# A change to a kernel

A Trainium2 kernel in Tile. Each change is traced through the code before it is run; then its result is given, and at the end why.

## The inputs

From the reference program:

~~~python
D_MODEL = 1024
BATCH = 1
SEQ = 256
DEPTH = 2
N_MEM = 256
N_A_LAYERS = DEPTH // 2
N_B_LAYERS = DEPTH - N_A_LAYERS
QBLOCK = 128
TOK_HEADS = 12
HEAD_DIM = 64
MEM_HEADS = 4
MEM_HEAD_DIM = 64
TOK_WIDTH = TOK_HEADS * HEAD_DIM
MEM_WIDTH = MEM_HEADS * MEM_HEAD_DIM
MIX_WIDTH = TOK_WIDTH + MEM_WIDTH
MLA_Q_RANK = 256
MLA_KV_RANK = 128
MLA_NOPE = 64
MLA_ROPE = 32
MLA_V = HEAD_DIM
ROPE_THETA = 10000.0
MLA_IN = MLA_Q_RANK + MLA_KV_RANK + MLA_ROPE + MEM_WIDTH
NSA_GROUPS = 2
NSA_HPG = TOK_HEADS // NSA_GROUPS
NSA_BRANCHES = 3
CMP_LEN = 32
CMP_STRIDE = 16
CMP_HIDDEN = 256
SEL_LEN = 64
SEL_TOPK = 16
WINDOW = 512
NSA_IN = TOK_WIDTH + TOK_HEADS * NSA_BRANCHES + MEM_WIDTH
NSA_KV = NSA_BRANCHES * 2 * NSA_GROUPS * HEAD_DIM
D_FF = 2816
DN_ALPHA = (2 * DEPTH) ** 0.25
DN_BETA = (8 * DEPTH) ** -0.25
LN_EPS = 1e-5
RMS_EPS = 1e-6
NEG = -1e30
FORCE_BONUS = 1e4
N_MIXERS = 2
N_A_LAYERS_2 = (DEPTH + N_MIXERS - 1) // N_MIXERS
N_B_LAYERS_2 = DEPTH // N_MIXERS
def setup_inputs(seed=0):
    out = dict(first_inputs(seed))
    for name, value in second_inputs(seed + 1).items():
        if name != "x":
            out[name + "_2"] = value
    return out
def setup_inputs(seed=0):
    import zlib
    import numpy as np
    out = dict(_drawn_inputs(seed))
    spreads = {}
    factors = {'mla_q_norm_g': 8.0,
     'mla_kv_norm_g': 8.0,
     'cmp_pos': 3.388,
     'cmp_b1': 8.0,
     'norm_g_2': 3.07,
     'hg_norm_g_2': 8.0,
     'lru_b_a_2': 50.492,
     'lru_b_x_2': 36.223,
     'final_g_2': 8.694,
     'lru_conv_b_2': 3.328}
    for name, (base, spread) in spreads.items():
        noise = np.random.default_rng([zlib.crc32(name.encode()), seed]).standard_normal(out[name].shape)
        drawn = base * np.exp(spread * noise) if base else spread * noise
        out[name] = __import__('jax').numpy.asarray(drawn.astype(out[name].dtype))
    for name, factor in factors.items():
        out[name] = (out[name] * factor).astype(out[name].dtype)
    return out
~~~

## The kernel

This version passes the check below. Parts that the changes do not touch are left out, as marked.

~~~python
import math
from collections import deque
from contextlib import ExitStack, contextmanager
import numpy as np
import concourse.bass as bass
import concourse.tile as tile
from concourse import mybir
F32 = mybir.dt.float32
F32R = mybir.dt.float32r
BF16 = mybir.dt.bfloat16
U32 = mybir.dt.uint32
AF = mybir.ActivationFunctionType
ALU = mybir.AluOpType
AX = mybir.AxisListType
PSUM = bass.MemoryType.PSUM
D = 1024
T = 256
# ... lines 18 to 21 left out
NEXP = 128
# ... lines 23 to 34 left out
CST_PARTS = (("ident", 128), ("iota", 128), ("dist", 256), ("causal", 256), ("cos", 256), ("sin", 256),
# ... lines 36 to 53 left out
def shape_constants():
# ... lines 55 to 60 left out
    put("iota", np.tile(np.arange(128), (128, 1)))
# ... lines 62 to 92 left out
def layout(x):
    a = {}
    a["cst"] = shape_constants()
    a["vec"] = np.concatenate([x[k].reshape(-1, 128).T for k, _ in VEC_PARTS], axis=1)
# ... lines 97 to 144 left out
    ga = np.stack([x["lru_w_a_2"][0], x["lru_w_x_2"][0]])
    a["lrug"] = ga.reshape(2, 2, 4, 2, 128, 2, 128).transpose(2, 1, 4, 0, 5, 3, 6)
# ... lines 147 to 152 left out
class Kernel:
    def __init__(self, ctx, tc, A, out):
        self.tc, self.nc, self.A, self.out = tc, tc.nc, A, out
        nc = self.nc
        self.cp = ctx.enter_context(tc.tile_pool(name="cst", bufs=1))
# ... lines 158 to 164 left out
        self.lo_pat = "VP"
# ... lines 166 to 174 left out
        self.X = self.cp.tile([128, KT, T], F32, name="X")
# ... lines 176 to 188 left out
    def constants(self, phases, bp):
        self.nc.sync.dma_start(self.VEC, self.A["vec"])
        self.ident = self.load_const("ident")
        self.iota = self.load_const("iota")
# ... lines 193 to 216 left out
    def lo_engine(self):
# ... lines 218 to 220 left out
        e = self.lo_pat[self.lo_n % len(self.lo_pat)]
        self.lo_n += 1
        return self.nc.vector if e == "V" else self.nc.gpsimd
    def split(self, src, hi, lo, eng=None):
        e = self.hi_pat[self.hi_n % len(self.hi_pat)]
        self.hi_n += 1
        if e == "V":
            self.nc.vector.tensor_copy(hi, src)
        else:
            self.nc.scalar.activation(hi, src, AF.Copy)
        (eng or self.lo_engine()).tensor_tensor(lo, src, hi, op=ALU.subtract)
# ... lines 232 to 250 left out
    def wload(self, src, shape, pool=None):
        r = self.shaped((pool or self.slot("raw")).tile([128, 1024], F32, name="raw", tag="raw"), shape)
        self.nc.sync.dma_start(r, src)
        return r
    def wsplit(self, src, shape):
        raw = self.wload(src, shape)
# ... lines 257 to 266 left out
    def linear(self, out, wsrc, kt, xin, chunk=8):
# ... lines 268 to 270 left out
        while k0 < kt:
# ... lines 272 to 277 left out
            elif self.fresh == "banks":
# ... lines 279 to 286 left out
    def emit(main, side=(), rate=1.0):
        steps = (x for g in side for x in g)
        due = 0.0
        for _ in main:
            due += rate
            while due >= 1.0:
# ... lines 293 to 299 left out
    def fill(self, n, after):
        self.due += n
        while self.due >= 1.0:
            self.due -= 1.0
            if self.fills:
                self.fills.popleft()(after)
    def drain_fills(self):
        while self.fills:
            self.fills.popleft()(self.X[:, 0, 0:1])
    def start(self, weights):
# ... lines 310 to 313 left out
        for ks in parts:
            nc.sync.dma_start(self.X[:, ks], self.A["xT"][:, ks])
            if weights:
                nc.sync.dma_start(raw[:, ks], self.A["gu"][0, 0, 0][:, ks])
        for ks in parts:
            for k in (ks.start, ks.start + 1):
                self.split(self.X[:, k], self.XH[:, k], self.XL[:, k])
            if weights:
                self.split(raw[:, ks], hi[:, ks], lo[:, ks])
        if weights:
            self.first = (hi, lo)
            self.fresh = "channels"
    def rstd(self, var, eps, r):
        nc = self.nc
        nc.scalar.activation(r, var, AF.Sqrt, bias=eps)
        nc.vector.reciprocal(r, r)
# ... lines 330 to 333 left out
    def resid_sum(self, pool, k, ps, apart):
        nc = self.nc
        X = self.X
        nc.vector.scalar_tensor_tensor(X[:, k], X[:, k], ALPHA, ps, op0=ALU.mult, op1=ALU.add)
        if k == 0:
            self.S = [pool.tile([128, T], F32, name="S", tag="S", bufs=1)]
        elif k == 1:
            nc.vector.tensor_add(self.S[0], X[:, 0], X[:, 1])
        elif k == KT - 1 and apart:
            self.S.append(X[:, k])
        else:
            nc.vector.tensor_add(self.S[0], self.S[0], X[:, k])
    def layer_norm(self, pool, l, n, mid=(), then=None):
        nc, X = self.nc, self.X
# ... lines 348 to 358 left out
        for q in range(4):
            xs = X[:, 2 * q:2 * q + 2]
            nc.vector.tensor_sub(xs, xs, mu[:, None, :].to_broadcast([128, 2, T]))
# ... lines 362 to 386 left out
        for k in range(KT):
            nc.vector.scalar_tensor_tensor(X[:, k], X[:, k], vec("ln_g", k), r, op0=ALU.mult, op1=ALU.mult)
            if not then:
                nc.scalar.activation(self.XH[:, k], X[:, k], AF.Identity, bias=vec("ln_b", k))
# ... lines 391 to 394 left out
        for k in range(KT):
            nc.vector.scalar_tensor_tensor(self.XL[:, k], X[:, k], vec("ln_b", k), self.XH[:, k],
                                           op0=ALU.add, op1=ALU.subtract)
            nc.scalar.activation(X[:, k], X[:, k], AF.Identity, bias=vec("ln_b", k))
    def ffn(self, l, i, side=(), steps=0, mid=(), then=None):
        nc, tc = self.nc, self.tc
        li = 2 * l + i
        with self.stream(4, 3), tc.tile_pool(name="ffn", bufs=2) as pool:
# ... lines 403 to 405 left out
            self.begin(pool, [gu[li, j, s] for j in range(3) for s in range(2)])
            def body():
# ... lines 408 to 429 left out
                for k in range(KT):
# ... lines 431 to 433 left out
                    if k < 5:
                        self.fill(0.97, self.X[:, k, 0:1])
# ... lines 436 to 439 left out
    def softmax(self, pool, parts, scale, guard, gate=None):
# ... lines 441 to 444 left out
        z, P = (x[:, n] for x in self.zp)
        st = pool.tile([128, 3, m], F32, name="st", tag="st", bufs=4)
        at = 0
        for i, (sc, bias, n) in enumerate(parts):
# ... lines 449 to 451 left out
            nc.scalar.activation(P[:, cs], z[:, cs], AF.Exp, scale=-1.0, bias=st[:, 0, i:i + 1],
# ... lines 453 to 456 left out
        nc.vector.reciprocal(st[:, 2], st[:, 1])
        if gate is not None:
            nc.vector.tensor_tensor(st[:, 2], st[:, 2], gate, op=ALU.mult)
        at = 0
        for i, (sc, bias, n) in enumerate(parts):
            cs = slice(at, at + n)
            nc.vector.tensor_scalar(P[:, cs], P[:, cs], st[:, 2, i:i + 1], None, op0=ALU.mult)
            at += n
        return P
    def causal_pt(self, pool, score, bias, scale, gate=None):
# ... lines 467 to 470 left out
        P = self.softmax(pool, ((sc[:, :128], bias[:, 128:], 128), (sc[:, 128:384], bias, 256)), scale, True, gate)
        pt = self.ps("ax", 2)
        for b in range(3):
            bs = slice(b * 128, b * 128 + 128)
            nc.tensor.transpose(pt[:, bs], P[:, bs], self.ident)
        PT = pool.tile([128, 384], F32, name="PT", tag="PT", bufs=3)
        nc.scalar.activation(PT, pt[:, :384], AF.Copy)
# ... lines 478 to 486 left out
    def mem_keys(self, l):
# ... lines 488 to 490 left out
        for j in range(2):
            p = self.ps("ax")
            self.linear(p[:, :T], self.A["memk"][l, j], KT, self.mem)
            for i in range(2):
                bs = slice(64 * i, 64 * i + 64)
                nc.scalar.activation(km[bs, 2 * j + i], p[bs, :T], AF.Copy)
            yield
    def natural(self, wsrc, x, store):
# ... lines 499 to 512 left out
        nc.scalar.activation(store.rearrange("p a b -> p (a b)"), p, AF.Copy)
    def mem_values(self, l):
        return self.natural(self.A["memv"][l], self.mem, self.memkv[l][1])
    def mem_attention(self, pool, l, qm, mixout):
        nc = self.nc
        km, vm = self.memkv[l]
        for h in range(4):
# ... lines 520 to 525 left out
            P = self.softmax(pool, [(sc[:, a * T:a * T + T], self.zero[:, :T], T) for a in range(2)], 0.125, False)
            pt = self.ps("ax", 2)
            for a in range(2):
                for m in range(2):
                    nc.tensor.transpose(pt[:, m * T + a * 128:m * T + a * 128 + 128],
                                        P[:, a * T + m * 128:a * T + m * 128 + 128], self.ident)
            PT = pool.tile([128, 512], F32, name="PM", tag="PM", bufs=2)
            nc.scalar.activation(PT, pt, AF.Copy)
# ... lines 534 to 539 left out
    def split_ps(self, p, hi, lo):
        self.nc.scalar.activation(hi, p, AF.Copy)
        self.nc.vector.tensor_tensor(lo, p, hi, op=ALU.subtract)
    def mix_start(self, l, mix):
        self.l, self.mix = l, mix
        self.ob = self.ps("ax", 3)
        self.zp = [self.cp.tile([128, 4, 512], F32, name=n, tag=t) for n, t in (("z", "XH"), ("P", "XL"))]
# ... lines 547 to 554 left out
    def project_out(self, i):
# ... lines 556 to 562 left out
        for b in range(4):
# ... lines 564 to 567 left out
            if t == KT - 1:
                X = self.X[:, 2 * b:2 * b + 2]
                self.nc.vector.scalar_tensor_tensor(X, X, ALPHA, self.acc[b].rearrange("p (k t) -> p k t", t=T),
                                                    op0=ALU.mult, op1=ALU.add)
    def mix_end(self, pool, mid=(), then=None):
        self.input_tiles()
        self.S = [self.X[:, k] for k in range(8)]
        self.layer_norm(pool, self.l, 1, mid, then)
    def rms_lat(self, pool, src, gains, n, ones, nh, nl):
        nc = self.nc
        ms = self.ps("ax")[:, :T]
        for i in range(n):
            sq = pool.tile([128, T], F32, name="sql", tag="sql", bufs=2)
            nc.scalar.activation(sq, src[:, i], AF.Square)
            nc.tensor.matmul(ms, ones, sq, start=i == 0, stop=i == n - 1)
        r = self.rstd(ms, self.eps6, self.RS2)
        for i in range(n):
            nc.vector.scalar_tensor_tensor(src[:, i], src[:, i], gains[:, i:i + 1], r, op0=ALU.mult, op1=ALU.mult)
            self.split(src[:, i], nh[:, i], nl[:, i])
# ... lines 587 to 593 left out
    def mla(self, l, mid=()):
        nc, tc, A = self.nc, self.tc, self.A
        with self.stream(2, 2), tc.tile_pool(name="mla", bufs=1) as pool:
# ... lines 597 to 610 left out
            nc.scalar.activation(ckv[:, 0], p[:, :T], AF.Copy)
# ... lines 612 to 615 left out
            for i in range(2):
                nc.scalar.activation(cq[:, i], p[:, i * T:(i + 1) * T], AF.Copy)
# ... lines 618 to 625 left out
            nc.scalar.activation(qm.rearrange("p a b -> p (a b)"), p, AF.Copy)
            nc.vector.tensor_copy(kt[64:96], kr[64:96, None, :].to_broadcast([32, 12, T]))
# ... lines 628 to 633 left out
            for i in range(3):
# ... lines 635 to 638 left out
                for b in range(2):
                    nc.scalar.activation(kt[0:64, 4 * i + b:4 * i + b + 3:2],
                                         p[64 * b:64 * b + 64].rearrange("p (j t) -> p j t", t=T), AF.Copy)
            hi, lo = self.wsplit(A["ukv"][:, 768:], (768,))
            for a in range(2):
                ts = slice(a * 128, a * 128 + 128)
                for c in range(2):
# ... lines 646 to 651 left out
                    nc.scalar.activation(v[:, a, cs], p[:, :384], AF.Copy)
            for c in range(3):
# ... lines 654 to 666 left out
                for b in range(2):
                    nc.scalar.activation(qt[0:64, 4 * c + b:4 * c + b + 3:2],
                                         ps[0][64 * b:64 * b + 64].rearrange("p (j t) -> p j t", t=T), AF.Copy)
# ... lines 670 to 673 left out
            for h in range(12):
# ... lines 675 to 684 left out
                if h % 2 == 1:
# ... lines 686 to 688 left out
                    done.append(i)
# ... lines 690 to 693 left out
    def nsa_kv(self, pool, tp):
# ... lines 695 to 704 left out
        for j in range(2):
            zz = tp.tile([128, 2, T + 16], F32, name="zz", tag="zz", bufs=1)
            for g in range(2):
                p = self.ps("ax")
                self.linear(p[:, :T], A["nsak"][2 * j + g], KT, self.xin)
                nc.scalar.activation(zz[0:64, g, :T], p[0:64, :T], AF.Copy)
                nc.scalar.activation(zz[64:128, g, 0:T - 1], p[64:128, 1:T], AF.Copy)
                yield
            blk = tp.tile([128, 16, 2, 15], F32, name="blk", tag="blk", bufs=1)
            for g in range(2):
                for hh in range(2):
                    s = zz[:, g, hh * 16:hh * 16 + 240].rearrange("p (n l two) -> p l n two", l=8, two=2)
                    pos = csm[:, 16 * j + 8 * hh:16 * j + 8 * hh + 8]
                    nc.vector.tensor_tensor(blk[:, 8 * hh:8 * hh + 8, g], s[:, :, :, 0],
                                            pos[:, :, None].to_broadcast([128, 8, 15]), op=ALU.add)
# ... lines 720 to 733 left out
            nc.scalar.activation(raw[:30], ph[:30, :256], AF.Copy)
            hid = tp.tile([128, 2, 30], F32, name="hid", tag="hid", bufs=2)
            for m in range(2):
                p = self.ps("ax")
                nc.tensor.transpose(p[:, :30], raw[:30, m * 128:m * 128 + 128], self.ident[:30, :30])
                nc.scalar.activation(hid[:, m], p[:, :30], AF.Gelu_apprx_tanh, bias=self.vec("cmp_b1", 2 * j + m))
# ... lines 740 to 742 left out
            if j == 0:
# ... lines 744 to 747 left out
                for g in range(2):
                    gs = slice(64 * g, 64 * g + 64)
                    nc.scalar.activation(kc[gs, g, :15], p[gs, :15], AF.Copy)
            else:
# ... lines 752 to 756 left out
                for r in range(4):
                    rs = slice(32 * r, 32 * r + 15)
                    nc.scalar.activation(vc[rs], p[rs, :128].rearrange("p (g d) -> p g d", d=64), AF.Copy)
        for b in range(2):
            p = self.ps("ax")
            self.linear(p[:, :T], A["nsak"][4 + b], KT, self.xin)
            for g in range(2):
                gs = slice(64 * g, 64 * g + 64)
                nc.scalar.activation(kk[gs, b, g], p[gs, :T], AF.Copy)
# ... lines 766 to 768 left out
    def nsa(self, l):
        nc, tc, A = self.nc, self.tc, self.A
        kk, vv, kc, vc = self.nsakv
        with self.stream(2, 2), tc.tile_pool(name="nsa", bufs=1) as pool:
# ... lines 773 to 777 left out
            gate = pool.tile([128, 2, 36], F32, name="gate")
            for a in range(2):
                p = self.ps("ax")
                for k in range(KT):
                    nc.tensor.matmul(p[:, :36], self.X[:, k, a * 128:a * 128 + 128], wg[:, k],
                                     start=k == 0, stop=k == KT - 1)
                nc.scalar.activation(gate[:, a], p[:, :36], AF.Sigmoid)
            q = pool.tile([128, 8, T], F32, name="q")
            for i in range(4):
# ... lines 787 to 789 left out
                nc.scalar.activation(q[:, 2 * i:2 * i + 2].rearrange("p a b -> p (a b)"), p, AF.Copy)
# ... lines 791 to 795 left out
            for a in range(2):
# ... lines 797 to 806 left out
                nc.vector.tensor_reduce(mx[:, :, 0], zc, axis=AX.X, op=ALU.max)
                nc.vector.tensor_tensor(zc, zc, mx[:, :, 0:1].to_broadcast([128, 12, 15]), op=ALU.subtract)
                nc.scalar.activation(zc, zc, AF.Exp, scale=0.125)
                cm = cmask[:, 15 * a:15 * a + 15]
                nc.vector.tensor_tensor(zc, zc, cm[:, None, :].to_broadcast([128, 12, 15]), op=ALU.mult)
                nc.vector.tensor_reduce(mx[:, :, 0], zc, axis=AX.X, op=ALU.add)
                nc.vector.tensor_scalar(mx[:, :, 0], mx[:, :, 0], 1e-30, None, op0=ALU.max)
                nc.vector.reciprocal(mx[:, :, 1], mx[:, :, 0])
                g0 = gate[:, a].rearrange("p (h b) -> p h b", b=3)[:, :, 0]
# ... lines 816 to 818 left out
                nc.vector.tensor_tensor(Pc[:, :, :15], zc, mx[:, :, 1:2].to_broadcast([128, 12, 15]), op=ALU.mult)
# ... lines 820 to 824 left out
                nc.scalar.activation(PcT[:, :, a * 128:a * 128 + 128],
                                     pt[:, :384].rearrange("p (a b) -> p a b", b=128), AF.Copy)
# ... lines 827 to 829 left out
            for i in range(6):
                o = self.mixed()
                for g in range(2):
# ... lines 833 to 837 left out
                    for b in range(2):
# ... lines 839 to 841 left out
                        PT = self.causal_pt(pool, score, bias, 0.125, gate[:, :, 3 * h + 1 + b])
# ... lines 843 to 849 left out
                done.append(i)
# ... lines 851 to 854 left out
    def plan_ada(self, pool):
# ... lines 856 to 866 left out
        for l in range(2):
            for j in range(48):
                self.fills.append(lambda after, l=l, j=j: one(l, j, after))
# ... lines 870 to 879 left out
    def raw_start(self, pend):
# ... lines 881 to 890 left out
        self.add = add
# ... lines 892 to 900 left out
        nc.vector.tensor_tensor(self.XLc[:, :, T:], cols, self.XHc[:, :, T:], op=ALU.subtract)
    def raw_hi(self, k):
        self.nc.scalar.activation(self.XH[:, k], self.X[:, k], AF.Copy, scale=self.raw_gain[:, k:k + 1])
    def raw_lo(self, k):
        self.nc.vector.scalar_tensor_tensor(self.XL[:, k], self.X[:, k], self.raw_gain[:, k:k + 1], self.XH[:, k],
                                            op0=ALU.mult, op1=ALU.subtract)
    def begin(self, pool, srcs, hm=None, norm=True):
        if not self.pend:
            return
        kind = self.pend[0]
        if kind == "ln":
            hm = self.X
        elif hm is None:
            hm = pool.tile([128, KT, T], F32, name="hm", tag="hm", bufs=1)
        self.fresh = "banks"
        self.calm = 2
        for n, src in enumerate(srcs):
            if n == 2:
                self.stat()
            if norm and n == len(srcs) - 1:
                self.norm_x(hm)
            p = self.ps(("mm", "ax")[n % 2])[:, :T + 2]
            self.linear(p, src, KT, (self.XHc, self.XLc))
            self.raws.append(p)
        if not srcs:
            self.stat()
            self.norm_x(hm)
        if norm:
            self.norm_split(hm)
        self.pend = None
# ... lines 931 to 934 left out
    def norm_x(self, hm):
        for k in range(KT):
            self.nc.vector.scalar_tensor_tensor(hm[:, k], self.X[:, k], self.gain[:, k:k + 1], self.RS,
                                                op0=ALU.mult, op1=ALU.mult)
        self.fresh = "channels"
    def norm_split(self, hm):
        nc = self.nc
        for k in range(KT):
            add = self.add[:, k:k + 1]
            nc.scalar.activation(self.XH[:, k], hm[:, k], AF.Identity, bias=add)
            nc.vector.scalar_tensor_tensor(self.XL[:, k], hm[:, k], add, self.XH[:, k], op0=ALU.add, op1=ALU.subtract)
        if hm is self.X:
            self.adds.extend((k, self.add[:, k:k + 1]) for k in range(KT))
        self.fresh = "channels"
    def add_later(self, n=KT):
        for _ in range(min(n, len(self.adds))):
            k, add = self.adds.popleft()
            self.nc.scalar.activation(self.X[:, k], self.X[:, k], AF.Identity, bias=add)
    def begin_mod(self, pool, l, i, srcs, hm=None, norm=True):
# ... lines 954 to 959 left out
        self.begin(pool, srcs, hm, norm)
    def product(self, wsrc, pool, tmp=None):
# ... lines 962 to 966 left out
        p = self.raws.popleft()
# ... lines 968 to 979 left out
    def rms_sum(self, pool, gains=None):
        nc, X = self.nc, self.X
        shift, self.shift = self.shift, None
        S = self.RS
        for k in range(KT):
            sq = S if k == 0 else pool.tile([128, T], F32, name="sqx", tag="sqx", bufs=3)
            nc.scalar.activation(sq, X[:, k], AF.Square, bias=shift[k] if shift else 0.0)
            if gains is not None and k > 2:
                nc.tensor.matmul(ms, self.ONED, sq, start=False, stop=k == KT - 1)
            elif k:
# ... lines 990 to 994 left out
        if gains is not None:
            for k in range(KT):
                if "PA"[k % 2] == "A":
                    nc.scalar.activation(X[:, k], X[:, k], AF.Copy, scale=gains[:, k:k + 1])
                else:
                    nc.gpsimd.tensor_scalar(X[:, k], X[:, k], gains[:, k:k + 1], None, op0=ALU.mult)
            self.rstd(ms, self.eps6, S)
    def add_shift(self, shift):
        if shift:
            for k in range(KT):
                self.nc.vector.tensor_scalar(self.X[:, k], self.X[:, k], shift[k], None, op0=ALU.add)
    def gated_resid(self, l, i, k, ps):
        g = self.MOD[:, l, 24 * i + 16 + k:24 * i + 17 + k]
        self.nc.vector.scalar_tensor_tensor(self.X[:, k], ps, g, self.X[:, k], op0=ALU.mult, op1=ALU.add)
    def hgrn(self, l):
        nc, tc, A = self.nc, self.tc, self.A
        with self.stream(2, 1), tc.tile_pool(name="hg", bufs=1) as pool:
# ... lines 1012 to 1032 left out
            def values(n):
# ... lines 1034 to 1045 left out
                for a in range(2):
                    nc.scalar.activation(v[:, a, n * 512:n * 512 + 512], p[a], AF.Copy)
            def gate(i):
# ... lines 1049 to 1053 left out
            def both(n, dst, fn):
                if self.raws:
                    for s in range(2):
                        p, b = self.product(A["hgin"][n + s], pool)
                        nc.scalar.activation(dst[:, s], p, fn, bias=b)
# ... lines 1059 to 1064 left out
                nc.scalar.activation(dst.rearrange("p a b -> p (a b)"), p, fn)
            pairs = {}
            def project(pr):
# ... lines 1068 to 1072 left out
                for _ in both(6 * pr, q, AF.Identity):
                    yield
                for d in range(2):
                    for _ in both(6 * pr + 2 + 2 * d, f[:, d], AF.Sigmoid):
# ... lines 1077 to 1083 left out
            def attend(pr):
# ... lines 1085 to 1094 left out
                nc.scalar.activation(diagonal(AT), quarters(pd), AF.Copy)
                E = f.rearrange("p d s t -> p (d s t)")
                for li, h in enumerate(LEVELS):
# ... lines 1098 to 1100 left out
                    for par in range(2):
                        nc.scalar.activation(half(KC, par, h), half(K[:, par], par, h), AF.Copy)
# ... lines 1103 to 1106 left out
                    mk = lev[:, li].bitcast(U32)[:, None, None, :].to_broadcast([128, 2, 2, 128])
# ... lines 1108 to 1110 left out
                    for dst, src, par, oth, eng in (
# ... lines 1112 to 1115 left out
                        eng.tensor_tensor(half(dst, par, h), half(src, par, h), oth.to_broadcast([128, 2 * nb, h]),
                                          op=ALU.mult)
                    for d in range(2):
                        nc.scalar.activation(half(nQ[:, d], 1 - d, h), half(Q[:, d], 1 - d, h), AF.Copy)
# ... lines 1120 to 1132 left out
                nc.scalar.activation(AT[:, :, 0, 128:256], px[:, :, 0], AF.Copy)
                nc.scalar.activation(AT[:, :, 1, 0:128], px[:, :, 1], AF.Copy)
                pairs[pr] = AT
            def apply(pr):
# ... lines 1137 to 1148 left out
                nc.scalar.activation(O[:, pr].rearrange("p n c -> p (n c)"), po, AF.Copy)
            self.lo_pat = "PPV"
            self.emit(project(0))
            for pr in range(4):
                side = [[project(1), values(0)], [project(2), values(1)], [project(3), gate(0)],
                        [gate(1), gate(2)]][pr]
                self.emit(attend(pr), side, (10, 10, 8, 4)[pr] / 7)
                apply(pr)
            self.emit(gate(3))
            def normalise(r0, r1):
                nc.scalar.activation(ssq[:, r0:r1], ssq[:, r0:r1], AF.Sqrt, scale=1.0 / 128, bias=self.eps6)
                nc.vector.reciprocal(ssq[:, r0:r1], ssq[:, r0:r1])
# ... lines 1161 to 1176 left out
            self.lo_pat = "VP"
    def prepare(self):
# ... lines 1179 to 1182 left out
        nc.scalar.activation(lb[:, 1], lb[:, 0], AF.Exp)
        nc.vector.reciprocal(lb[:, 2], lb[:, 1])
# ... lines 1185 to 1195 left out
        nc.scalar.activation(w[:, 0], w[:, 0], AF.Exp, scale=-1.0)
        nc.vector.tensor_scalar(w[:, 1], w[:, 0], 2.0, None, op0=ALU.add)
        nc.vector.reciprocal(w[:, 2], w[:, 1])
# ... lines 1199 to 1235 left out
    def lru(self, l):
        nc, tc, A = self.nc, self.tc, self.A
        with self.stream(3, 3), tc.tile_pool(name="lru", bufs=1) as pool:
# ... lines 1239 to 1243 left out
            R = pool.tile([128, 2, KT, T], F32, name="R")
            Y = pool.tile([128, KT, T], F32, name="Y")
            self.begin_mod(pool, l, 0, [A["lruin"][n] for n in range(8)], Y, norm=False)
            IG = pool.tile([128, 2, KT, T], F32, name="IG")
            HS = pool.tile([128, 2, KT, T], F32, name="HS")
# ... lines 1249 to 1251 left out
            def conv(i):
                for s in range(2):
                    k = 2 * i + s
                    p = self.raws.popleft()
# ... lines 1256 to 1259 left out
                    nc.vector.tensor_scalar(ends, b[:, :, None].to_broadcast([128, 2, 2]), -1.0, None, op0=ALU.mult)
# ... lines 1261 to 1268 left out
            for b in range(4):
                conv(b)
                if b:
                    self.hi_pat = "VA"
                    self.lo_pat = "VPP"
                for d in range(2):
                    hi, lo = self.wsplit(A["lrug"][b, d], (2, 2, 2, 128))
                    for gt in range(2):
# ... lines 1277 to 1281 left out
                        dst = (R, IG)[gt]
                        bias = ("lru_b_a_2", "lru_b_x_2")[gt]
                        for n in range(2):
                            k = 2 * b + n
                            c = 8 * d + k
                            nc.scalar.activation(dst[:, d, k], p[:, n * T:(n + 1) * T], AF.Sigmoid,
                                                 bias=self.vec(bias, c))
                            if gt == 1 and c == 15:
                                zero_after(0, dst[:, d, k, 0:1])
# ... lines 1291 to 1293 left out
                    nc.scalar.activation(HS[:, d, k2], R[:, d, k2], AF.Tanh)
# ... lines 1295 to 1298 left out
            self.hi_pat = "V"
            self.lo_pat = "VPP"
# ... lines 1301 to 1306 left out
            for i in range(4):
                ks = slice(2 * i, 2 * i + 2)
                for d in range(2):
                    nc.scalar.activation(R[:, d, ks], R[:, d, ks], AF.Exp, scale=-2.0, bias=late[:, 0:1])
# ... lines 1311 to 1313 left out
            for i in range(4):
                for d in range(2):
                    x = HS[:, d, 2 * i:2 * i + 2]
                    nc.scalar.activation(x, x, AF.Sqrt, bias=late[:, 1:2])
            zero_after(2, HS[:, 1, KT - 1, 0:1])
            def recurrence(i):
                ks = slice(2 * i, 2 * i + 2)
                for d in range(2):
                    nc.vector.tensor_tensor(IG[:, d, ks], IG[:, d, ks], HS[:, d, ks], op=ALU.mult)
                    rv = (lambda x: x[:, ::-1]) if d else (lambda x: x)
                    for k in range(2 * i, 2 * i + 2):
                        nc.vector.tensor_tensor_scan(rv(HS[:, d, k]), rv(R[:, d, k]), rv(IG[:, d, k]), 0.0,
                                                     op0=ALU.mult, op1=ALU.add)
                nc.vector.tensor_tensor(HS[:, 0, ks], HS[:, 0, ks], HS[:, 1, ks], op=ALU.add)
            recurrence(0)
            for k in range(KT):
                nc.vector.tensor_scalar(YB[:, k:k + 1], YB[:, k:k + 1], late[:, 2:3], None, op0=ALU.add)
                nc.scalar.activation(Y[:, k], Y[:, k], AF.Gelu_apprx_tanh, bias=YB[:, k:k + 1])
            self.hi_pat = "A"
            self.lo_pat = "P"
            self.sqrt_soon(pool, Y[:, KT - 1, 0:1])
            def operands(k):
                if k % 2 == 0 and k < 6:
                    recurrence(k // 2 + 1)
                nc.vector.tensor_tensor(HS[:, 0, k], HS[:, 0, k], Y[:, k], op=ALU.mult)
                self.split(HS[:, 0, k], yh[:, k], yl[:, k], nc.vector)
                return (*self.wsplit(A["lruout"][k], (8, 128)), yh[:, k], yl[:, k])
            self.accumulate(l, 0, KT, operands, (l, 1))
            self.rms_sum(pool)
            self.lo_pat = "VP"
    def peer(self, l):
        nc, tc, A = self.nc, self.tc, self.A
        with ExitStack() as st:
            pool = st.enter_context(tc.tile_pool(name="peer", bufs=1))
            M = pool.tile([128, NEXP, T], F32, name="M")
            gst = ExitStack()
            gpool = gst.enter_context(tc.tile_pool(name="pgate", bufs=1))
            tail = M[:, 104:128].rearrange("p a b -> p (a b)")
            SV = [tail[:, a * 256:a * 256 + 256].rearrange("p (h j) -> p h j", j=16) for a in range(2)]
            SI = [tail[:, 512 + a * 256:768 + a * 256].rearrange("p (h j) -> p h j", j=16) for a in range(2)]
            scratch = tail[:, 1024:]
            CA = [scratch[:, i * 512:i * 512 + 256] for i in range(2)]
            CB = [scratch[:, i * 512 + 256:i * 512 + 512] for i in range(2)]
            EQ = scratch[:, 1024:3072]
            IDX = scratch[:, 3072:3840].rearrange("p (i t) -> p i t", t=T)
            HB = scratch[:, 3840:4096].rearrange("p (s h j) -> p s h j", h=8, j=16)
            QB = [EQ[:, i * 256:i * 256 + 256] for i in range(4)]
            SB = [scratch[:, 4608 + i * 128:4736 + i * 128] for i in range(2)]
            kt = M[:, 88:96].rearrange("p a b -> p (a b)").rearrange("p (h k) -> p h k", k=128)
            nc.sync.dma_start(kt, A["keys"][l])
            def first_level(hp, sc, a):
                v = SV[a][:, hp]
                ix = SI[a][:, hp].bitcast(U32)
                s2 = SB[a]
                nc.vector.max(v[:, 0:8], sc)
                nc.vector.max_index(ix[:, 0:8], v[:, 0:8], sc)
                nc.vector.match_replace(s2, v[:, 0:8], sc, -3e38)
                nc.vector.max(v[:, 8:16], s2)
                nc.vector.max_index(ix[:, 8:16], v[:, 8:16], s2)
            sc = [None, None]
            def score(hp):
                for a in range(2):
                    if hp % 4 == 0:
                        sc[a] = self.ps("ax")
                    s = sc[a][:, (hp % 4) * 128:(hp % 4) * 128 + 128]
                    nc.tensor.matmul(s, QB[hp % 4][:, a * 128:a * 128 + 128], kt[:, hp], start=True, stop=True)
                if hp % 4 == 3:
                    for i in range(4):
                        for a in range(2):
                            first_level(hp - 3 + i, sc[a][:, i * 128:i * 128 + 128], a)
            self.lo_pat = "P"
            self.begin_mod(gpool, l, 1, [A["wq"][l, n] for n in range(4)], M[:, :8])
            for hp in range(16):
                p, b = self.product(A["wq"][l, hp], gpool,
                                    (IDX[:, 0, 2 * hp:2 * hp + 2], EQ[:, 1024 + hp % 4 * 256:1280 + hp % 4 * 256]))
                nc.scalar.activation(QB[hp % 4], p, AF.Identity, bias=b)
                if hp >= 2:
                    score(hp - 2)
            score(14)
            score(15)
            todo = deque()
            TOP = [IDX[:, 0, a * 128:a * 128 + 128].rearrange("p (h j) -> p h j", j=16) for a in range(2)]
            POS = [IDX[:, 1, a * 128:a * 128 + 128].rearrange("p (h j) -> p h j", j=16) for a in range(2)]
            def second_level(h, a):
                ca, cb = CA[h % 2], CB[h % 2]
                s1, s2 = SV[a][:, 2 * h], SV[a][:, 2 * h + 1]
                nc.vector.tensor_tensor(ca.rearrange("p (a b) -> p a b", b=16),
                                        s1[:, :, None].to_broadcast([128, 16, 16]),
                                        s2[:, None, :].to_broadcast([128, 16, 16]), op=ALU.add)
                t, ix = TOP[a][:, h], POS[a][:, h].bitcast(U32)
                nc.vector.max(t[:, 0:8], ca)
                nc.vector.max_index(ix[:, 0:8], t[:, 0:8], ca)
# ... lines 1406 to 1436 stand in the diff
            nc.vector.tensor_copy(iota4, self.iota[:, :, None].to_broadcast([128, 128, 4]))
            def turn(a):
                p = self.ps("ax")
                for i in range(3):
                    nc.tensor.transpose(p[:, i * 128:i * 128 + 128], IDX[:, i, a * 128:a * 128 + 128], self.ident)
                ts = slice(a * 128, a * 128 + 128)
                nc.scalar.activation(CT[:, :, ts], p[:, :256].rearrange("p (a b) -> p a b", b=128), AF.Copy)
                w, rest = p[:, 256:384], scratch[:, :128]
                for i in range(3):
                    nc.vector.tensor_copy(W3[:, i, ts], w)
# ... lines 1447 to 1457 stand in the diff
                ts = slice(t0, t0 + 4)
                oh = gpool.tile([128, 4, 128, 4], BF16, name="oh", tag="oh", bufs=2)
                first = gpool.tile([128, 128, 4], BF16, name="first", tag="first", bufs=1)
                for dst, n in ((first, 0), (oh[:, 0], 1)):
                    nc.vector.tensor_tensor(dst, iota4, CT[:, n, None, ts].to_broadcast([128, 128, 4]), op=ALU.is_equal)
                nc.vector.tensor_tensor(oh[:, 1:], first[:, None].to_broadcast([128, 3, 128, 4]),
                                        W3[:, :, None, ts].to_broadcast([128, 3, 128, 4]), op=ALU.mult)
                p = self.ps()
                for t in range(4):
                    for n in range(3):
                        nc.tensor.matmul(p[:, t * 128:t * 128 + 128], oh[:, 0, :, t], oh[:, 1 + n, :, t],
                                         start=n == 0, stop=n == 2)
                pv = p.rearrange("p (t i) -> p i t", i=128)
                n = done[0]
                if n:
                    nc.vector.tensor_tensor(M[:, :n, ts], M[:, :n, ts], pv[:, :n], op=ALU.mult)
                if n < NEXP:
                    nc.scalar.activation(M[:, n:, ts], pv[:, n:], AF.Copy)
                done[1] = t0 + 4
            def u_tile(i):
                p = self.ps()
                self.linear(p[:, :T], A["pu"][l, i], KT, self.xin)
                n = done[1]
# ... lines 1481 to 1489 stand in the diff
                ah = vpool.tile([128, T], F32R, name="ah", tag="ah", bufs=3)
                al = vpool.tile([128, T], F32R, name="al", tag="al", bufs=3)
                self.split(M[:, i], ah, al, nc.vector)
# ... lines 1493 to 1522 stand in the diff
            self.accumulate(l, 1, NEXP, v_operands, None if l else (1, 0))
            if l:
                self.rms_sum(vpool, self.vec("final_g_2", 0, 8))
                self.pend = ("final",)
            else:
                self.rms_sum(vpool)
            self.lo_pat = "VP"
    def final(self):
        nc, X = self.nc, self.X
        with self.tc.tile_pool(name="fin", bufs=1) as pool:
            if not self.pend:
                self.rms_sum(pool, self.vec("final_g_2", 0, 8))
            for k, eng in ((6, nc.gpsimd), (0, nc.vector), (2, nc.vector), (4, nc.vector)):
                x = X[:, k:k + 2]
                eng.tensor_tensor(x, x, self.RS[:, None, :].to_broadcast([128, 2, T]), op=ALU.mult)
            for k, queue in ((0, nc.sync), (6, nc.scalar), (2, nc.sync), (4, nc.scalar)):
                queue.dma_start(self.out[:, k:k + 2], X[:, k:k + 2])
    outraw = ("raw", "raw")
    def first_block(self, phases, st, bp):
        tc = self.tc
        self.zero = self.const_tile("zero", [128, T], 0.0, bp)
        self.memkv = [(bp.tile([128, 4, T], F32, name=f"km{l}", bufs=1), bp.tile([128, 2, T], F32, name=f"vm{l}", bufs=1))
                      for l in range(2)]
        consts = self.constants(phases, bp)
        if "ffn00" not in phases:
            for _ in consts:
                pass
        mems = ExitStack()
        mp = mems.enter_context(tc.tile_pool(name="memp", bufs=1))
        todo = {("a", n): g for n, g in enumerate([lambda: self.mem_load(mp), lambda: self.mem_keys(0),
                                                  lambda: self.mem_values(0), lambda: self.mem_keys(1),
                                                  lambda: self.mem_values(1)])}
        def take(*ns):
            for n in ns:
                g = todo.pop(("a", n), None)
                if g:
                    yield from g()
        def need(*ns):
            for _ in take(*ns):
                pass
        if "ffn00" in phases:
            self.ffn(0, 0, [consts, take(0, 1)], 7, take(2))
        need(0, 1, 2)
        if "mla" in phases:
            self.mla(0, take(3))
        if "ffn01" in phases:
            self.ffn(0, 1, [take(3)], 2, take(4), "raw")
        need(3, 4)
        mems.close()
        if "ffn10" in phases:
            pool = st.enter_context(tc.tile_pool(name="nsakv", bufs=1))
            with tc.tile_pool(name="nsatmp", bufs=1) as tp:
                self.ffn(1, 0, [self.nsa_kv(pool, tp)], 14, self.nsa_later())
        if "nsa" in phases:
            self.nsa(1)
        if "ffn11" in phases:
            self.ffn(1, 1, then="mod")
    def nsa_later(self):
        yield from self.nsa_values()
    def store_x(self):
        if self.pend and self.pend[0] == "ln":
            self.begin(None, ())
        self.add_later()
        self.add_shift(self.shift)
        self.nc.sync.dma_start(self.out, self.X)
    def run(self, phases):
        tc, nc = self.tc, self.nc
        first = [p for p in phases if p in ("ffn00", "mla", "ffn01", "ffn10", "nsa", "ffn11")]
        self.start("ffn00" in phases)
        early = ExitStack()
        self.RS2 = early.enter_context(tc.tile_pool(name="rs2", bufs=1)).tile([128, T], F32, name="RS2")
        with ExitStack() as st:
            bp = st.enter_context(tc.tile_pool(name="blk", bufs=1))
            self.adap = st.enter_context(tc.tile_pool(name="ada", bufs=2))
            if first:
                self.first_block(phases, st, bp)
            else:
                for _ in self.constants(phases, bp):
                    pass
            self.drain_fills()
        if "ffn11" not in phases and "ada" in phases:
            self.finish_ada()
        for l in range(2):
            if ("hgrn", "lru")[l] in phases:
                (self.hgrn, self.lru)[l](l)
            early.close()
# ... lines 1609 to 1633 left out
~~~

## The check

Each version is built for the chip and then run in the instruction-level simulator with its race detector on. The run must end, and the outputs must be finite and agree with the reference within bounds. A version can fail by a data race, a semaphore race, a deadlock, NaN or inf, wrong values, a read of memory that it has not written, or a refusal by the build. The simulator fills memory that was never written with NaN and refuses most reads of bytes that still belong to an earlier tile. Tile gives a tile its slot at its first write; tiles of one tag take their slots in the order in which the code first writes them, while other ready work may be reordered; a deadlock over slots is found when the kernel is built. The race detector takes semaphore waits and drains, with what follows from them, as order. Queue order serves between TensorE's matmuls and transposes, except in the row-tile case below; on another engine it does not order a compute instruction's write after an earlier compute instruction's read, whatever the distance. It also counts as data races, when nothing orders them, two engines on one PSUM bank and 32-partition quadrant, reads included; two matmuls from different row tiles of one tiling mode into one bank and quadrant; and two Pool instructions in which different Q7 cores both read or both write the same 16 partitions, the cores being counted from each operand's start partition. A wait on an engine's compute instruction covers its earlier compute instructions. Most reads of SBUF or PSUM bytes last written under another tensor's name are refused, padding included.

## Change 1, to the kernel above

~~~diff
--- before.py
+++ after.py
@@ -1406,31 +1406,44 @@
                 nc.vector.match_replace(cb, t[:, 0:8], ca, -3e38)
                 nc.vector.max(t[:, 8:16], cb)
                 nc.vector.max_index(ix[:, 8:16], t[:, 8:16], cb)
+            spare = scratch[:, 4096:4608].bitcast(BF16)
+            KK = spare[:, 0:256].rearrange("p (k j) -> p k j", j=16)
+            HS = spare[:, 256:512].rearrange("p (s h j) -> p s h j", h=8, j=16)
+            IB = spare[:, 512:768].rearrange("p (h s j) -> p s h j", s=2, j=16)
+            both = EQ.bitcast(BF16)
+            EB = both[:, 0:2048].rearrange("p (h k j) -> p h k j", k=16, j=16)
+            RB = both[:, 2048:4096].rearrange("p (h k j) -> p h k j", k=16, j=16)
             def decode(a):
                 w = IDX[:, 2, a * 128:a * 128 + 128].rearrange("p (h j) -> p h j", j=16)
                 st_ = gpool.tile([128, 2, 8], F32, name="gst", tag="gst", bufs=1)
-                nc.vector.tensor_tensor(w, TOP[a], TOP[a][:, :, 0:1].to_broadcast([128, 8, 16]), op=ALU.subtract)
-                nc.scalar.activation(w, w, AF.Exp)
-                nc.vector.tensor_reduce(st_[:, 0], w, axis=AX.X, op=ALU.add)
-                nc.vector.reciprocal(st_[:, 1], st_[:, 0])
-                nc.vector.tensor_tensor(w, w, st_[:, 1][:, :, None].to_broadcast([128, 8, 16]), op=ALU.mult)
                 pos = POS[a].bitcast(U32)
-                hb = HB
-                nc.vector.tensor_scalar(hb[:, 0].bitcast(U32), pos, 4, None, op0=ALU.logical_shift_right)
-                nc.vector.tensor_scalar(hb[:, 1].bitcast(U32), pos, 15, None, op0=ALU.bitwise_and)
-                nc.vector.tensor_copy(hb, hb.bitcast(U32))
-                nc.vector.tensor_copy(SI[a], SI[a].bitcast(U32))
-                e = EQ.rearrange("p (h k j) -> p h k j", k=16, j=16)
-                io = self.iota[:, 0:16]
-                for s in range(2):
-                    src = SI[a].rearrange("p (h s) j -> p h s j", s=2)[:, :, s]
-                    dst = (TOP[a], POS[a])[s]
-                    for h in range(8):
-                        nc.vector.tensor_tensor(e[:, h], hb[:, s, h][:, :, None].to_broadcast([128, 16, 16]),
-                                                io[:, None, :].to_broadcast([128, 16, 16]), op=ALU.is_equal)
-                        nc.vector.tensor_tensor(e[:, h], e[:, h], src[:, h][:, None, :].to_broadcast([128, 16, 16]),
-                                                op=ALU.mult)
-                    nc.vector.tensor_reduce(dst, e, axis=AX.X, op=ALU.add)
+                def begin():
+                    if a == 0:
+                        nc.vector.tensor_copy(KK, self.iota[:, 0:16, None].to_broadcast([128, 16, 16]))
+                    nc.vector.tensor_tensor(w, TOP[a], TOP[a][:, :, 0:1].to_broadcast([128, 8, 16]), op=ALU.subtract)
+                    nc.vector.tensor_copy(IB, SI[a].bitcast(U32).rearrange("p (h s) j -> p s h j", s=2))
+                    hb = HB
+                    nc.vector.tensor_scalar(hb[:, 0].bitcast(U32), pos, 4, None, op0=ALU.logical_shift_right)
+                    nc.vector.tensor_scalar(hb[:, 1].bitcast(U32), pos, 15, None, op0=ALU.bitwise_and)
+                    nc.vector.tensor_copy(HS, hb.bitcast(U32))
+                def exponents():
+                    nc.scalar.activation(w, w, AF.Exp)
+                def spread(s):
+                    nc.scalar.activation(RB, IB[:, s, :, :, None].to_broadcast([128, 8, 16, 16]), AF.Copy)
+                def look_up(s):
+                    tt = nc.vector.tensor_tensor
+                    tt(EB, HS[:, s, :, None, :].to_broadcast([128, 8, 16, 16]),
+                       KK[:, None].to_broadcast([128, 8, 16, 16]), op=ALU.is_equal)
+                    tt(EB, EB, RB, op=ALU.mult)
+                    for n in (8, 4, 2):
+                        tt(EB[:, :, :n], EB[:, :, :n], EB[:, :, n:2 * n], op=ALU.add)
+                    tt((TOP[a], POS[a])[s], EB[:, :, 0], EB[:, :, 1], op=ALU.add)
+                def weights():
+                    nc.vector.tensor_reduce(st_[:, 0], w, axis=AX.X, op=ALU.add)
+                    nc.vector.reciprocal(st_[:, 1], st_[:, 0])
+                    nc.vector.tensor_tensor(w, w, st_[:, 1][:, :, None].to_broadcast([128, 8, 16]), op=ALU.mult)
+                return [(2.0, begin), (0.0, lambda: spread(0)), (0.5, exponents), (4.2, lambda: look_up(0)),
+                        (0.0, lambda: spread(1)), (1.0, weights), (4.2, lambda: look_up(1))]
             CT = gpool.tile([128, 2, T], BF16, name="CT")
             W3 = gpool.tile([128, 3, T], BF16, name="W3")
             iota4 = gpool.tile([128, 128, 4], BF16, name="iota4")
@@ -1447,11 +1460,6 @@
                     if i < 2:
                         nc.vector.tensor_tensor(rest, w, W3[:, i, ts], op=ALU.subtract)
                         w = rest
-            for a in range(2):
-                for h in range(8):
-                    todo.append((2.2, lambda h=h, a=a: second_level(h, a)))
-                todo.append((14, lambda a=a: decode(a)))
-                todo.append((0.5, lambda a=a: turn(a)))
             done = [0, 0]
             def gates(g):
                 t0 = 4 * g
@@ -1481,9 +1489,8 @@
                 if n < T:
                     nc.scalar.activation(M[:, i, n:], p[:, n:T], AF.Gelu_apprx_tanh)
                 if n:
-                    ga = pool.tile([128, T], F32, name="ga", tag="al", bufs=2)
-                    nc.scalar.activation(ga[:, :n], p[:, :n], AF.Gelu_apprx_tanh)
-                    nc.vector.tensor_tensor(M[:, i, :n], M[:, i, :n], ga[:, :n], op=ALU.mult)
+                    nc.scalar.activation(p[:, :n], p[:, :n], AF.Gelu_apprx_tanh)
+                    nc.vector.tensor_tensor(M[:, i, :n], M[:, i, :n], p[:, :n], op=ALU.mult)
                 done[0] = i + 1
             def v_operands(i):
                 hi, lo = self.wsplit(A["pv"][l, i], (8, 128))
@@ -1493,30 +1500,27 @@
                 if i == 8:
                     self.sqrt_soon(vpool, M[:, NEXP - 1, 0:1])
                 return hi, lo, ah, al
+            ng = T // 4
+            second = [[(2.4, lambda h=h, a=a: second_level(h, a)) for h in range(8)] for a in range(2)]
+            turns = [(1.0, lambda a=a: turn(a)) for a in range(2)]
+            gate = [(2.2, lambda g=g: gates(g)) for g in range(ng)]
+            todo.extend(second[0] + decode(0) + second[1][:2] + turns[:1])
+            for h in range(2, 8):
+                todo.extend([second[1][h], gate[h - 2]])
+            todo.extend(decode(1) + gate[6:8] + turns[1:] + gate[8:])
             budget = 0.0
-            ng = T // 4
-            g = 0
             self.lo_pat = "P"
             for i in range(NEXP):
                 u_tile(i)
-                if todo:
-                    budget += 2.4
-                    while todo and budget >= todo[0][0]:
-                        c, fn = todo.popleft()
-                        budget -= c
-                        fn()
-                    if not todo:
-                        budget = 0.0
-                        self.lo_pat = "PVPVP"
-                elif g < ng:
-                    budget += 0.85
-                    while budget >= 1.0 and g < ng:
-                        budget -= 1.0
-                        gates(g)
-                        g += 1
-            while g < ng:
-                gates(g)
-                g += 1
+                early = len(todo) > ng - 8
+                self.lo_pat = "P" if early else "V"
+                budget += 2.4 if early else 1.65
+                while todo and budget >= todo[0][0]:
+                    c, fn = todo.popleft()
+                    budget -= c
+                    fn()
+            while todo:
+                todo.popleft()[1]()
             gst.close()
             vpool = st.enter_context(tc.tile_pool(name="pv", bufs=1))
             self.lo_pat = "VPVPV"
~~~

### Trace

1. Hunks in order.
 - `decode` becomes seven timed pieces. It adds `spare` at `scratch[:, 4096:4608]` holding `KK`, `HS` and `IB`, and bf16 views `EB` and `RB` over `EQ`. `KK` is written only when `a == 0`.
 - The old `todo` filling is removed.
 - `u_tile` drops tile `ga` (tag `al`) and puts the Gelu in place in PSUM `p[:, :n]`.
 - A new schedule puts gates 0 to 5 between the second-half `second_level` calls, and gates 6 and 7 before `turn(1)`. `lo_pat` and the budgets change.

2. Space inside `tail`. `M[:, 104:128]` is 24 x 256 = 6144 floats, and `scratch` is its last 5120. Scratch 4096:4608 lies between `HB` (3840:4096) and `SB` (4608:4864), so no printed view overlaps it. It gives 1024 bf16 elements, and 768 are used. `EQ` has 2048 floats, or 4096 bf16, and `EB` and `RB` take 2048 each. The sizes fit.

3. Shapes and operands. `IB` takes `[2, 8, 16]` from `p (h s) j -> p s h j`, and `SI[a]` has 16 rows, which matches. `RB` is written from `IB[:, s, :, :, None]` over `[128, 8, 16, 16]`, three free dims on ScalarE, SBUF to SBUF. In `look_up` the dims are h, k, j: `HS` gives j, `KK` gives k and `RB` gives the index at k. The adds with n = 8, 4, 2 and the last add fold 16 k values. Only one term is non-zero and indices are below 128, so bf16 is exact. The adds write `:n` over their own first input at equal addresses, and `n:2*n` is disjoint. The decoding alone is sound.

4. Does `spread(1)` overwrite `RB` before `look_up(0)` has read it? It is issued after `look_up(0)` on ScalarE, and both name bytes of `M`. Tile tracks that write-after-read and emits the semaphore. The same holds for `exponents` before `weights`. Both `gst` tiles are requested while the list is built, but they are first written in `weights`, for a=0 and then a=1, so the one slot turns over in order.

5. In-place Gelu. ScalarE writes `p[:, :n]` in fp32, a 4-byte dtype as the Trainium skill's PSUM page requires. The following multiply has only one PSUM input, since `M` is in SBUF. ScalarE and VectorE share the bank, but the read depends on the write, so they are ordered. The operand is legal.

6. Schedule by hand. The costs before gate 0 are 8 x 2.4 = 19.2, then decode(0) 11.9, two second levels 4.8, turn(0) 1.0 and `second[1][2]` 2.4, giving 39.3. Gate 0 adds 2.2, for 41.5. At 2.4 per trip it runs in trip i = 17 (43.2 available), with `done[0]` = 18. Gate 5 is reached at 64.5, in trip 26. decode(1), gates 6 and 7 and turn(1) end at 81.8, in trip 34. The remaining 56 gates cost 123.2, about 75 trips at 1.65, and end near i = 109.

7. Do early gates have their inputs? Gates 0 to 7 read tokens 0 to 31 of `CT` and `W3`. `turn(0)` writes tokens 0 to 127 before gate 0, and gate 32 upward comes after `turn(1)`. This closes at `second[1][:2] + turns[:1]`.

8. What do early gates write? The line is `nc.scalar.activation(M[:, n:, ts], pv[:, n:], AF.Copy)`. With n = 18 it writes rows 18 to 127, columns 0 to 3, on all partitions. Rows 104 to 127 are `tail`, which is still live. In the old order every gate came after `todo` had emptied; now six precede decode(1).
 - `SV[1]` is row 105. Gates 0 to 5 hit columns 0 to 23, which is hp 0 and half of hp 1. Those were read in `second[1][0]`, so this is harmless.
 - `SI[1]` is row 107 (tail 768:1024). Columns 0 to 23 hold all of hp 0 and the first 8 indices of hp 1. decode(1) reads them later through `IB`, so gate values stand there.
 - `KK` starts at scratch 4096, or tail 5120, which is row 124. Columns 0 to 23 are bf16 elements 0 to 47, the rows k = 0, 1, 2. They are not rewritten for a = 1, so decode(1) compares against wrong constants in every head.
 - `TOP` and `POS` for a = 1 are columns 128 to 255 of rows 120 and 121, which are untouched.
 The selected experts of tokens 128 to 255 come out wrong.

9. The other direction: do later scratch writes destroy gate values? `CA`/`CB` are rows 108/109 for even h and rows 110/111 for odd h. Gate 0 fills their columns 0 to 3 after h = 2. Then `second_level(7, 1)` rewrites rows 110 and 111 whole, after gates 0 to 4 (columns 0 to 19). Row 109 is last rewritten at h = 6, after gates 0 to 3 (columns 0 to 15). decode(1) also overwrites rows 112 to 119, row 123 and parts of 124 and 125. None of those columns is regated, since each gate runs once.

10. What is left there? `match_replace(cb, t[:, 0:8], ca, -3e38)` puts -3e38 at the eight greatest sums. The two lists are in descending order, so position 0 is the greatest sum on every partition. Row 111 column 0 therefore holds -3e38 on all 128 partitions, and row 109 column 0 does too. `turn(1)` touches only `scratch[:, :128]`, which is row 108. Gates 5 to 63 write columns 20 and up. Nothing printed clears column 0.

11. Following it: at i = 111, `done[1]` is far above 20, so `M[:, 111, :n]` is multiplied by Gelu values of ordinary size. That gives about 1e37 to 1e38 for token 0. `split` keeps it in `ah`, and the expert matmul sums 128 such rows into token 0's residual. Even with small weights the sum is far above 1.8e19. `accumulate` is partly unseen, but `self.rms_sum(vpool)` follows for l = 0, and `nc.scalar.activation(sq, X[:, k], AF.Square, ...)` squares it. The fp32 square overflows to inf.

12. Does ordering save or alter this? All these accesses are to one tile, `M`, so Tile keeps the overlapping ones in program order. The corruption is deterministic and not a race. Every byte read was written, under the name `M`, so no unwritten read is met.

13. Remaining places. The tail loop `while todo` drains whatever is left before `gst.close()`. Dropping `ga` removes the only tile of tag `al` in `pool`, and with it that tag's two slots. `lo_pat` "V" only moves the subtraction to VectorE.

14. Weighing. Two faults are certain on every schedule: live indices and `KK` overwritten by gates 0 to 5, and gate columns overwritten by second-level scratch. The first alone would give finite wrong values. The second carries -3e38 into the residual, and its square should become inf in the norm of layer 0. The forecast is inf or NaN on the way, with plain wrong values as the alternative if the overflow is absorbed.

Verdict before the run: it produces NaN or inf (chance of passing: 3 in 100).

### Result

The version produced NaN or inf.

~~~text
NonfiniteError: M_15235 has 200 nonfinite elements, 0.6103515625%
~~~

## Trying a fix

Steps 9 to 11 found this: 200 of 32768 elements, one 128 by 256 row of `M`, likely 109 or 111, where -3e38 times Gelu overflows. Stage rows 104 to 127 of gates 0 to 7; that also closes step 8 and spares row 108 from `turn(1)`.

~~~diff
--- before.py
+++ after.py
@@ -1480,6 +1480,9 @@
                 if n:
                     nc.vector.tensor_tensor(M[:, :n, ts], M[:, :n, ts], pv[:, :n], op=ALU.mult)
-                if n < NEXP:
-                    nc.scalar.activation(M[:, n:, ts], pv[:, n:], AF.Copy)
+                top = 104 if g < 8 else NEXP
+                if n < top:
+                    nc.scalar.activation(M[:, n:top, ts], pv[:, n:top], AF.Copy)
+                if g < 8:
+                    nc.scalar.activation(M[:, 80:104, t0 + 128:t0 + 132], pv[:, 104:], AF.Copy)
                 done[1] = t0 + 4
             def u_tile(i):
@@ -1508,5 +1511,6 @@
             for h in range(2, 8):
                 todo.extend([second[1][h], gate[h - 2]])
-            todo.extend(decode(1) + gate[6:8] + turns[1:] + gate[8:])
+            restore = [(1.0, lambda: nc.vector.tensor_copy(M[:, 104:, :32], M[:, 80:104, 128:160]))]
+            todo.extend(decode(1) + gate[6:8] + turns[1:] + restore + gate[8:])
             budget = 0.0
             self.lo_pat = "P"
~~~

Gates 0 to 7 no longer touch `tail`. Their upper rows wait in rows 80 to 103, columns 128 to 159, and return after `turn(1)`, about trip 35, before `u_tile(80)` or gate 32 needs those places. `kt` is dead by then, and no new tile is needed. All 32 staged columns are written before the copy. The remaining risk is a second fault in the new bf16 decoding or the in-place Gelu, hidden so far; the trace found both sound. Chance of passing: 87 in 100.

The patched version passed the check.

The run confirms that the patched version passes; it was not run on a chip. It does not separate the sentinel fault from the overwritten indices and `KK`, or from the finite losses in gate columns that `second_level`, `decode(1)` and `turn(1)` overwrote, row 108 among them. The patch cures all of these. It keeps the early gates and adds eight staging writes and one copy, which gates 32 to 39 must follow. Moving gates 0 to 7 behind `turn(1)` would also serve, at the cost of that interleaving.

## Why change 1 failed

The rule is the code's own aliasing: `gates(g)` stores its four tokens in every row from `n` to 127, and rows 104 to 127 are also the top-k scratch. Tile keeps overlapping accesses in program order, so it preserves a wrong order too. Before the change every gate followed all of `todo`, the last `turn` included, so no scratch was live and none was written again. A chip would execute the same ordered overwrites and be harmed (not run).

The trace in hindsight. The forecast was right. Steps 8 to 10 decided it: early gates write the live tail, and later scratch leaves -3e38 in gate columns.

Step 11 is false in its size and place. It says "about 1e37 to 1e38" and awaits the overflow at the `AF.Square` in `rms_sum`. A Gelu value over 3.40/3.0, about 1.13, already overflows inside `M`, and the message names `M`. It follows token 0 alone, but 200 elements in one row are more than the 128 of column 0, so sentinels in other columns overflowed too. Its example i = 111 also comes later than i = 109, whose row holds such sentinels among columns 0 to 7. Its path through `accumulate` rested on left-out lines.

Step 14 repeats that place, the norm of layer 0. The overflow reported is in `M`, before any norm of that residual, so the run does not test the doubt whether an overflow there is absorbed.

To carry over. When a reordering moves a producer ahead of the last use of scratch aliased into its output, list the full slice that it writes, here `M[:, n:, ts]`. Check both directions: live scratch destroyed, and results later overwritten by scratch or sentinels.
